# A change to a kernel

A Trainium2 kernel in Tile. Each change is traced through the code before it is run; then its result is given, and at the end why.

## The inputs

From the reference program:

~~~python
D_MODEL = 1024
BATCH = 1
SEQ = 2048
DEPTH = 1
DEC_BATCH = 1
DEC_SEQ = 32
PAST_LEN = 512
CHUNK = 64
Q_BLOCK = 128
D_MIX = 2 * D_MODEL
D_SSM = D_MIX // 2
D_ATTN = D_MIX - D_SSM
SSM_HEAD_DIM = 64
N_SSM_HEADS = D_SSM // SSM_HEAD_DIM
N_GROUPS = 2
D_STATE = 128
D_BC = N_GROUPS * D_STATE
CONV_W = 4
D_XBC = D_SSM + 2 * D_BC
ATTN_HEAD_DIM = 64
N_ATTN_HEADS = D_ATTN // ATTN_HEAD_DIM
ATTN_SCALE = ATTN_HEAD_DIM ** -0.5
ALPHA = (2 * DEPTH) ** 0.25
BETA = (8 * DEPTH) ** -0.25
LN_EPS = 1e-5
RMS_EPS = 1e-5
Z_SSM_END = D_SSM
XBC_END = Z_SSM_END + D_XBC
DT_END = XBC_END + N_SSM_HEADS
Q_END = DT_END + D_ATTN
K_END = Q_END + D_ATTN
V_END = K_END + D_ATTN
Z_ATTN_END = V_END + D_ATTN
D_IN_PROJ = Z_ATTN_END + N_ATTN_HEADS
kernel_name = 'hymba_ssd_fox_streaming_step'
_first_inputs = setup_inputs
_narrow_inputs = setup_inputs
~~~

The reference program's inputs, by name, type and shape:

~~~text
x_prompt: float32 [1, 2048, 1024]
x_sample: float32 [1, 32, 1024]
cache_k: float32 [1, 1, 512, 16, 64]
cache_v: float32 [1, 1, 512, 16, 64]
cache_logf: float32 [1, 1, 512, 16]
state_conv: float32 [1, 1, 3, 1536]
state_ssm: float32 [1, 1, 16, 64, 128]
w_in: float32 [1, 1024, 6688]
conv_w: float32 [1, 4, 1536]
conv_b: float32 [1, 1536]
dt_bias: float32 [1, 16]
a_log: float32 [1, 16]
d_skip: float32 [1, 16]
ssm_norm_w: float32 [1, 1024]
f_bias: float32 [1, 16]
w_out: float32 [1, 2048, 1024]
ln_g: float32 [1, 1024]
ln_b: float32 [1, 1024]
~~~

## The kernel

This version passes the check below.

~~~python
from contextlib import ExitStack
import concourse.bass as bass
import concourse.tile as tile
from concourse import mybir
from concourse._compat import with_exitstack
F32 = mybir.dt.float32
F32R = mybir.dt.float32r
BF16 = mybir.dt.bfloat16
AF = mybir.ActivationFunctionType
ALU = mybir.AluOpType
AX = mybir.AxisListType
PSUM = bass.MemoryType.PSUM
DRAM = bass.MemoryType.DRAM
NT = 2080
SEQ = 2048
ND = 32
TB = 512
BL = [(0, 384), (384, 384), (768, 384), (1152, 512), (1664, 416)]
PAST = 512
ALPHA = 2.0 ** 0.25
EPS = 1e-5
NEG = -1.0e30
SB, MB, PR, NV, UG, OFF, HB, LEAD, FS, UB, C1, C2, TB0, YB, XB, RR, EV, XS, X0, PS, TX, TW, WB, WV, PO = 4, 2, 5, 2, 300, 1000, 1.0, 20, 1, 2, 1, 2, 3, 4, 3, 4, 3000, 6, 1, 2, "GGGG", "V", 1, "GV", 2
H0 = 40
KB, K2B, VB, FB, QA, QB = 6, 5, 5, 4, 4, 3
@with_exitstack
def hymba_step(
    ctx: ExitStack,
    tc: tile.TileContext,
    xT, x, w_ch, w_fd, w_tok, w_out, conv_w, conv_b, conv0, fd_bias, a_log, fd_sign,
    norm_w, d_skip, ln_g, ln_b, ckT, cv, clfT, h0T, ident, tri, smask,
    y_o, kT_o, v_o, lf_o, conv_o, hp_o, hs_o,
):
    nc = tc.nc
    V, A, G, T, S = nc.vector, nc.scalar, nc.gpsimd, nc.tensor, nc.sync
    dr = ctx.enter_context(tc.tile_pool(name="dr", bufs=1, space=DRAM))
    cst = ctx.enter_context(tc.tile_pool(name="cst", bufs=1))
    def dram(name, shape):
        return dr.tile(shape, F32, name=name)
    qh_d = [dram(f"qh{p}", [128, SEQ]) for p in range(8)]
    ql_d = [dram(f"ql{p}", [128, SEQ]) for p in range(8)]
    kh_d = [dram(f"kh{p}", [128, SEQ]) for p in range(8)]
    kl_d = [dram(f"kl{p}", [128, SEQ]) for p in range(8)]
    za_d = [dram(f"za{p}", [128, NT]) for p in range(8)]
    xc_d = dram("xc", [12, 128, NT])
    zs_d = dram("zs", [NT, 1024])
    v_d = [dram(f"v{p}", [SEQ, 256]) for p in range(4)]
    vs_d = dram("vs", [ND, 1024])
    ya_d = [dram(f"ya{p}", [128, NT]) for p in range(8)]
    yh_d = [dram(f"yh{c}", [128, 8, 128]) for c in range(17)]
    yl_d = [dram(f"yl{c}", [128, 8, 128]) for c in range(17)]
    hp_d = [dram(f"hp{n}", [NT, 512]) for n in range(2)]
    sp_d = dram("sp", [32, NT])
    vv_d = dram("vv", [32, NT])
    fc_d = dram("fc", [16, SEQ])
    fs_d = dram("fs", [16, PAST + ND])
    cs_d = dram("cs", [16, NT])
    cl_d = dram("cl", [16, 17])
    fr_d = dram("fr", [16, 4])
    def const(name, shape, src, dtype=F32):
        t = cst.tile(shape, dtype, name=name)
        S.dma_start(t, src)
        return t
    pin = tc.keep_in_program_order
    strict = [False]
    def mm(*a, **k):
        ins = T.matmul(*a, **k)
        if strict[0]:
            pin(ins)
    def tp_(*a):
        ins = T.transpose(*a)
        if strict[0]:
            pin(ins)
    xp = ExitStack()
    stc = xp.enter_context(tc.tile_pool(name="stc", bufs=1))
    xpool = [xp.enter_context(tc.tile_pool(name=f"xp{b}", bufs=1)) for b in range(5)]
    wp = xp.enter_context(tc.tile_pool(name="wp", bufs=2))
    ps1 = xp.enter_context(tc.tile_pool(name="ps1", bufs=4, space=PSUM))
    xh, xl = [], []
    for b, (_, n) in enumerate(BL):
        xh.append(xpool[b].tile([128, 8, n], F32R, name=f"xh{b}"))
        xl.append(xpool[b].tile([128, 8, n], F32R, name=f"xl{b}"))
    def load_w(src, n, pool=None):
        pool = pool or wp
        hi = pool.tile([128, 8, n], F32R, tag="w_hi", name="w_hi")
        lo = pool.tile([128, 8, n], F32R, tag="w_lo", name="w_lo")
        m = 1024 // n
        for k in range(0, 8, m):
            raw = wp.tile([128, 1024], F32, tag="w_raw", name="w_raw", bufs=1)
            r = raw.rearrange("p (k c) -> p k c", c=n)
            S.dma_start(r, src[:, k:k + m, :])
            V.tensor_copy(hi[:, k:k + m, :], r)
            G.tensor_tensor(out=lo[:, k:k + m, :], in0=r, in1=hi[:, k:k + m, :].bitcast(F32), op=ALU.subtract)
        return hi, lo
    gr = tc.tile_pool(name="gp", bufs=1, side="right")
    gp = gr.__enter__()
    gq = tc.tile_pool(name="psg", bufs=2, space=PSUM)
    psg = gq.__enter__()
    cpx = tc.tile_pool(name="cp", bufs=3)
    cp = cpx.__enter__()
    xsx = tc.tile_pool(name="xst", bufs=XS)
    xst = xsx.__enter__()
    xsrc = xT.rearrange("(k p) t -> p k t", p=128)
    def load_x(b):
        t0, n = BL[b]
        m = 2 if b else X0
        for k in range(0, 8, m):
            ks = slice(k, k + m)
            raw = xst.tile([128, 2, TB], F32, name="x_raw")[:, 0:m, 0:n]
            S.dma_start(raw, xsrc[:, ks, t0:t0 + n])
            A.copy(xh[b][:, ks], raw)
            V.tensor_tensor(out=xl[b][:, ks], in0=raw, in1=xh[b][:, ks].bitcast(F32), op=ALU.subtract)
    W = 544
    w0 = load_w(w_fd, 128)
    load_x(0)
    sgn = gp.tile([128, 1], F32, name="sgn")
    S.dma_start(sgn, fd_sign)
    bia = gp.tile([128, 1], F32, name="bia")
    S.dma_start(bia, fd_bias)
    V.tensor_tensor(out=bia, in0=bia, in1=sgn, op=ALU.mult)
    wc0 = load_w(w_ch[0], 128)
    load_x(1)
    cw = const("cw", [128, 12, 4], conv_w)
    cb = const("cb", [128, 12], conv_b)
    c0 = const("c0", [128, 12, 3], conv0)
    cvo = cst.tile([128, 12, 6], F32, name="cvo")
    u = gp.tile([128, W], F32, name="u")
    def ch_mm(w, t0, n):
        hi, lo = w
        ps = ps1.tile([128, 512], F32, tag="ps", name="ps")
        b = [f for f, _ in BL].index(t0)
        for k in range(8):
            mm(ps[:, 0:n], lhsT=hi[:, k, :], rhs=xh[b][:, k, :], start=(k == 0), stop=False)
            mm(ps[:, 0:n], lhsT=hi[:, k, :], rhs=xl[b][:, k, :], start=False, stop=False)
            mm(ps[:, 0:n], lhsT=lo[:, k, :], rhs=xh[b][:, k, :], start=False, stop=(k == 7))
        return ps[:, 0:n]
    def conv_tile(c, w):
        xb = None
        for b, (t0, n) in enumerate(BL):
            ps = ch_mm(w, t0, n)
            prev, xb = xb, cp.tile([128, TB + 8], F32, name="xb")
            if b == 0:
                V.memset(xb[:, 0:3], 0.0)
            else:
                pn = BL[b - 1][1]
                V.tensor_copy(xb[:, 0:3], prev[:, pn:pn + 3])
            m, e = min(n, SEQ - t0), n
            A.copy(xb[:, 3:3 + m], ps[:, 0:m])
            if m < n:
                e = n + 3
                V.tensor_copy(xb[:, 3 + m:6 + m], c0[:, c, :])
                A.copy(xb[:, 6 + m:6 + n], ps[:, m:n])
                V.tensor_copy(cvo[:, c, 0:3], xb[:, m:m + 3])
                V.tensor_copy(cvo[:, c, 3:6], xb[:, e:e + 3])
            ac = cp.tile([128, TB + 4], F32, name="ac")
            V.tensor_scalar(out=ac[:, 0:e], in0=xb[:, 0:e], scalar1=cw[:, c, 0:1], scalar2=None,
                            op0=ALU.mult)
            for j in range(1, 4):
                V.scalar_tensor_tensor(out=ac[:, 0:e], in0=xb[:, j:j + e], scalar=cw[:, c, j:j + 1],
                                       in1=ac[:, 0:e], op0=ALU.mult, op1=ALU.add)
            A.activation(ac[:, 0:e], ac[:, 0:e], AF.Silu, bias=cb[:, c:c + 1])
            S.dma_start(xc_d[c, :, t0:t0 + m], ac[:, 0:m])
            if m < n:
                S.dma_start(xc_d[c, :, SEQ:NT], ac[:, m + 3:e])
            yield
    conv0_steps = conv_tile(0, wc0)
    for b, (t0, n) in enumerate(BL):
        ps = ch_mm(w0, t0, n)
        for r in range(5):
            f, e = max(t0, 512 * r), min(t0 + n, 512 * r + 512)
            if f < e:
                q = slice(32 * r, 32 * r + 32) if r < 4 else slice(0, 128)
                o = f - 512 * r + (512 if r == 4 else 0)
                A.activation(u[q, o:o + e - f], ps[q, f - t0:e - t0], AF.Identity, scale=sgn[q], bias=bia[q])
        if b + 2 < len(BL):
            load_x(b + 2)
        next(conv0_steps)
    next(conv0_steps, None)
    xsx.__exit__(None, None, None)
    g2x = tc.tile_pool(name="g2", bufs=1, side="right")
    g2 = g2x.__enter__()
    idf = const("idf", [128, 128], ident)
    trf = const("trf", [128, 128], tri)
    smf = gp.tile([64, 32], F32, name="smf")
    S.dma_start(smf, smask)
    idb = cst.tile([128, 128], BF16, name="idb")
    trb = cst.tile([128, 128], BF16, name="trb")
    trq = cst.tile([128, 128], BF16, name="trq")
    smb = cst.tile([64, 32], BF16, name="smb")
    V.tensor_copy(idb, idf)
    V.tensor_copy(smb, smf)
    pt = ps1.tile([128, 512], F32, tag="ps", name="pt")
    T.transpose(pt[:, 0:128], trf, idf)
    V.tensor_copy(trb, trf)
    V.tensor_copy(trq, pt[:, 0:128])
    nwt = const("nwt", [128, 8], norm_w)
    dsk = const("dsk", [128, 16], d_skip.to_broadcast([128, 16]))
    qs_s = cst.tile([128, 8, ND], F32, name="qs_s")
    ks_s = cst.tile([128, 8, ND], F32, name="ks_s")
    fcol = cst.tile([128, 16, 16], F32, name="fcol")
    frb = cst.tile([128, 16, 4], F32, name="frb")
    csc = stc.tile([128, 17, 16], F32, name="csc")
    dtc = stc.tile([128, 17, 16], F32, name="dtc")
    dte = stc.tile([128, 17, 16], F32, name="dte")
    ecs = stc.tile([128, 17, 16], F32, name="ecs")
    ecl = stc.tile([128, 16, 17], F32, name="ecl")
    def gates():
        alg = gp.tile([128, 1], F32, name="alg")
        S.dma_start(alg, a_log)
        A.activation(alg, alg, AF.Exp)
        V.tensor_scalar(out=alg, in0=alg, scalar1=-1.0, scalar2=None, op0=ALU.mult)
        e = gp.tile([128, W], F32, name="e")
        V.scalar_tensor_tensor(out=e, in0=u, scalar=-1.0, in1=u, op0=ALU.mult, op1=ALU.max)
        A.activation(e, e, AF.Exp, scale=-1.0)
        s = gp.tile([128, W], F32, name="s")
        V.tensor_scalar(out=s, in0=e, scalar1=2.0, scalar2=None, op0=ALU.add)
        V.reciprocal(s, s)
        V.tensor_tensor(out=s, in0=s, in1=e, op=ALU.mult)
        V.tensor_tensor(out=e, in0=s, in1=s, op=ALU.mult)
        po = gp.tile([128, W], F32, name="po")
        V.tensor_scalar(out=po, in0=e, scalar1=1.0 / 17, scalar2=None, op0=ALU.mult)
        for j in (15, 13, 11, 9, 7, 5, 3):
            V.scalar_tensor_tensor(out=po, in0=po, scalar=1.0 / j, in1=e, op0=ALU.add, op1=ALU.mult)
        V.scalar_tensor_tensor(out=po, in0=po, scalar=1.0, in1=s, op0=ALU.add, op1=ALU.mult)
        V.tensor_scalar(out=po, in0=po, scalar1=2.0, scalar2=None, op0=ALU.mult)
        V.scalar_tensor_tensor(out=po, in0=u, scalar=0.0, in1=po, op0=ALU.max, op1=ALU.add)
        V.tensor_scalar(out=s, in0=po, scalar1=alg, scalar2=None, op0=ALU.mult)
        for r in range(5):
            q = slice(32 * r, 32 * r + 32) if r < 4 else slice(0, 32)
            o = slice(0, 512) if r < 4 else slice(512, W)
            d = slice(512 * r, min(NT, 512 * r + 512))
            S.dma_start(sp_d[:, d], po[q, o])
            S.dma_start(vv_d[:, d], s[q, o])
            S.dma_start(lf_o[:, d], s[q, o][0:16])
        one = g2.tile([16, 1], F32, name="one")
        V.memset(one, 1.0)
        cl = g2.tile([16, 17], F32, name="cl")
        fr = g2.tile([16, 4], F32, name="fr")
        def scan(out, d, initial=0.0):
            V.tensor_tensor_scan(out=out, data0=one.to_broadcast([16, out.shape[1]]), data1=d, initial=initial,
                                 op0=ALU.mult, op1=ALU.add)
        def row(src, n, name):
            t = g2.tile([16, W], F32, tag="row", name=name, bufs=3)
            S.dma_start(t[:, 0:n], src)
            return t[:, 0:n]
        V.memset(csc, 0.0)
        V.memset(dtc, 0.0)
        last = 0.0
        fc = g2.tile([16, SEQ // 4], F32, name="fc")
        crr = g2.tile([16, 512], F32, name="crr")
        end = g2.tile([16, 1], F32, name="end")
        for r in range(5):
            n = 512 if r < 4 else ND
            d = slice(512 * r, 512 * r + n)
            if r < 4:
                lf = row(vv_d[0:16, d], n, "lf")
                scan(fc, lf, last)
                V.tensor_copy(end, fc[:, 511:512])
                last = end
                S.dma_start(fc_d[:, d], fc)
                V.tensor_copy(fr[:, r:r + 1], fc[:, 0:1])
            ad = row(vv_d[16:32, d], n, "ad")
            dt = row(sp_d[16:32, d], n, "dt")
            m = max(1, n // 128)
            for c in range(m):
                x_ = slice(128 * c, 128 * c + min(n, 128))
                scan(crr[:, x_], ad[:, x_])
                V.tensor_copy(cl[:, 4 * r + c:4 * r + c + 1], crr[:, x_.stop - 1:x_.stop])
            S.dma_start(cs_d[:, d], crr[:, 0:n])
            l = min(n, 128)
            for src, dst in ((crr, csc), (dt, dtc), (fc, fcol))[:3 if r < 4 else 2]:
                ps = psg.tile([128, 512], F32, tag="pg", name="pg")
                for c in range(m):
                    T.transpose(ps[0:l, c * 16:c * 16 + 16], src[:, c * 128:c * 128 + l], idf[0:16, 0:16])
                V.tensor_copy(dst[0:l, 4 * r:4 * r + m, :],
                              ps[0:l, 0:16 * m].rearrange("p (c h) -> p c h", h=16))
        S.dma_start(fr_d, fr)
        S.dma_start(frb, fr_d.rearrange("h g -> (h g)").unsqueeze(0).to_broadcast([128, 64]))
        lfs = row(clfT, PAST, "lfs")
        fs = g2.tile([16, W], F32, name="fs")
        scan(fs[:, 0:PAST], lfs)
        lfn = row(vv_d[0:16, SEQ:NT], ND, "lfn")
        V.tensor_copy(end, fs[:, PAST - 1:PAST])
        scan(fs[:, PAST:W], lfn, end)
        S.dma_start(fs_d, fs)
        S.dma_start(cl_d, cl)
        S.dma_start(ecl, cl_d.rearrange("h c -> (h c)").unsqueeze(0).to_broadcast([128, 272]))
        V.tensor_tensor(out=dte, in0=ecl.rearrange("p h c -> p c h"), in1=csc, op=ALU.subtract)
        A.activation(dte, dte, AF.Exp)
        V.tensor_tensor(out=dte, in0=dte, in1=dtc, op=ALU.mult)
        A.activation(ecs, csc, AF.Exp)
        A.activation(ecl, ecl, AF.Exp)
    gates()
    for c in range(1, 12):
        for _ in conv_tile(c, load_w(w_ch[c], 128)):
            pass
    cpx.__exit__(None, None, None)
    S.dma_start(conv_o.rearrange("(c p) j -> p c j", p=128), cvo)
    g2x.__exit__(None, None, None)
    gr.__exit__(None, None, None)
    gq.__exit__(None, None, None)
    with tc.tile_pool(name="tp", bufs=2) as tp, tc.tile_pool(name="wt", bufs=2, side="right") as wtp:
        for i in range(8):
            hi, lo = load_w(w_tok[i], 256, wtp)
            for t in range(17):
                t0 = t * 128 if t < 16 else NT - 128
                ps = ps1.tile([128, 512], F32, tag="ps", name="ps")[:, 0:256]
                b = max(q for q in range(5) if BL[q][0] <= t0)
                a = slice(t0 - BL[b][0], t0 - BL[b][0] + 128)
                for k in range(8):
                    T.matmul(ps, lhsT=xh[b][:, k, a], rhs=hi[:, k, :], start=(k == 0), stop=False)
                    T.matmul(ps, lhsT=xh[b][:, k, a], rhs=lo[:, k, :], start=False, stop=False)
                    T.matmul(ps, lhsT=xl[b][:, k, a], rhs=hi[:, k, :], start=False, stop=(k == 7))
                r = slice(0, 128) if t < 16 else slice(96, 128)
                ts = slice(t * 128, min(NT, t * 128 + 128))
                o = tp.tile([128, 256], F32, name="o")
                if i < 4:
                    A.activation(o[r], ps[r], AF.Silu)
                    S.dma_start(zs_d[ts, i * 256:i * 256 + 256], o[r])
                else:
                    j = i - 4
                    A.copy(o[r], ps[r])
                    S.dma_start(v_o[ts, j * 256:j * 256 + 256], o[r])
                    if t == 16:
                        S.dma_start(vs_d[:, j * 256:j * 256 + 256], o[r])
                        continue
                    S.dma_start(v_d[j][ts], o[r])
    sx = ExitStack()
    sp = sx.enter_context(tc.tile_pool(name="sp", bufs=1, side="right"))
    pss = sx.enter_context(tc.tile_pool(name="pss", bufs=4, space=PSUM, side="right"))
    hst = sp.tile([128, 1024], F32, name="hst")
    def ssd_half(c, g):
        L = 128 if c < 16 else ND
        t0 = c * 128
        gs = slice(512 * g, 512 * g + 512)
        hs = slice(8 * g, 8 * g + 8)
        def ps_():
            return pss.tile([128, 512], F32, tag="ss", name="ss_ps")
        def v3(t):
            return t[0:L].rearrange("p (h d) -> p h d", d=64)
        def bc(v):
            return v[0:L, c, hs].unsqueeze(2).to_broadcast([L, 8, 64])
        xt = sp.tile([128, 4, 128], F32, tag="xt", name="xt", bufs=2)[:, :, 0:L]
        S.dma_start(xt, xc_d[4 * g:4 * g + 4, :, t0:t0 + L].rearrange("i p t -> p i t"))
        xb = sp.tile([128, 2, 128], F32, tag="xb", name="xbc", bufs=2)[:, :, 0:L]
        S.dma_start(xb, xc_d[8 + g:12:2, :, t0:t0 + L].rearrange("i p t -> p i t"))
        bT, cT = xb[:, 0, :], xb[:, 1, :]
        wt = sp.tile([128, 8, 128], F32, tag="wt", name="wt", bufs=2)[0:L, :, 0:L]
        S.dma_start(wt, cs_d[hs, t0:t0 + L].unsqueeze(0).to_broadcast([L, 8, L]))
        for h in range(8):
            V.scalar_tensor_tensor(out=wt[:, h], in0=wt[:, h], scalar=csc[0:L, c, 8 * g + h:8 * g + h + 1],
                                   in1=trf[0:L, 0:L], op0=ALU.subtract, op1=ALU.add)
        A.activation(wt, wt, AF.Exp)
        yield
        zc = sp.tile([128, 512], F32, tag="zc", name="zc")
        S.dma_start(zc[0:L], zs_d[t0:t0 + L, gs])
        pc = ps_()
        mm(pc[0:L, 0:L], lhsT=bT, rhs=cT, start=True, stop=True)
        tp_(pc[0:L, 128:256], bT, idf)
        V.tensor_tensor(out=wt, in0=wt, in1=pc[0:L, 0:L].unsqueeze(1).to_broadcast([L, 8, L]), op=ALU.mult)
        bt = sp.tile([128, 128], F32, tag="bt", name="bt")
        A.copy(bt[0:L], pc[0:L, 128:256])
        px = ps_()
        for i in range(4):
            tp_(px[0:L, i * 128:i * 128 + 128], xt[:, i, :], idf)
        xs = sp.tile([128, 512], F32, tag="xs", name="xs", bufs=2)
        xd = sp.tile([128, 512], F32, tag="xd", name="xd")
        xe = sp.tile([128, 512], F32, tag="xe", name="xe")
        A.copy(xs[0:L], px[0:L])
        G.tensor_tensor(out=v3(xd), in0=v3(xs), in1=bc(dtc), op=ALU.mult)
        V.tensor_tensor(out=v3(xe), in0=v3(px), in1=bc(dte), op=ALU.mult)
        G.tensor_tensor(out=v3(xs), in0=v3(xs), in1=dsk[0:L, hs].unsqueeze(2).to_broadcast([L, 8, 64]),
                        op=ALU.mult)
        yield
        yv = sp.tile([128, 512], F32, tag="yv", name="yv", bufs=2)
        add = xs
        if c > 0:
            py = ps_()
            mm(py[0:L], lhsT=cT, rhs=hst[:, gs], start=True, stop=True)
            V.tensor_tensor(out=v3(yv), in0=v3(py), in1=bc(ecs), op=ALU.mult)
            G.tensor_tensor(out=yv[0:L], in0=yv[0:L], in1=xs[0:L], op=ALU.add)
            add = yv
        pd = ps_()
        for h in range(8):
            mm(pd[0:L, 64 * h:64 * h + 64], lhsT=wt[:, h], rhs=xd[0:L, 64 * h:64 * h + 64],
                     start=True, stop=True)
        V.tensor_tensor(out=yv[0:L], in0=pd[0:L], in1=add[0:L], op=ALU.add)
        G.tensor_tensor(out=yv[0:L], in0=yv[0:L], in1=zc[0:L], op=ALU.mult)
        ph = ps_()
        mm(ph, lhsT=bt[0:L], rhs=xe[0:L], start=True, stop=True)
        if c > 0:
            h3 = hst[:, gs].rearrange("p (h d) -> p h d", d=64)
            G.tensor_tensor(out=h3, in0=h3, in1=ecl[:, hs, c].unsqueeze(2).to_broadcast([128, 8, 64]),
                            op=ALU.mult)
            V.tensor_tensor(out=hst[:, gs], in0=ph, in1=hst[:, gs], op=ALU.add)
        else:
            V.tensor_copy(hst[:, gs], ph)
        ss = sp.tile([128, 3], F32, tag="ss", name="ss", bufs=2)
        m, r, q = ss[0:L, 0:1], ss[0:L, 1:2], ss[0:L, 2:3]
        A.activation(xd[0:L], yv[0:L], AF.Square, accum_out=m)
        V.tensor_scalar(out=m, in0=m, scalar1=1.0 / 512, scalar2=EPS, op0=ALU.mult, op1=ALU.add)
        A.activation(r, m, AF.Ln)
        A.activation(r, r, AF.Exp, scale=-0.5)
        V.tensor_tensor(out=q, in0=r, in1=r, op=ALU.mult)
        V.tensor_tensor(out=q, in0=q, in1=m, op=ALU.mult)
        V.tensor_scalar(out=q, in0=q, scalar1=-0.5, scalar2=1.5, op0=ALU.mult, op1=ALU.add)
        V.tensor_tensor(out=r, in0=r, in1=q, op=ALU.mult)
        A.activation(yv[0:L], yv[0:L], AF.Copy, scale=r)
        yield
        pq = ps_()
        for i in range(4):
            tp_(pq[:, 128 * i:128 * i + L], yv[0:L, 128 * i:128 * i + 128], idf[0:L, 0:L])
        p4 = pq.rearrange("p (i t) -> p i t", t=128)[:, :, 0:L]
        yh = sp.tile([128, 4, 128], F32R, tag="yh", name="yh")[:, :, 0:L]
        yl = sp.tile([128, 4, 128], F32R, tag="yl", name="yl")[:, :, 0:L]
        V.tensor_tensor(out=yh, in0=p4, in1=nwt[:, 4 * g:4 * g + 4].unsqueeze(2).to_broadcast([128, 4, L]),
                        op=ALU.mult)
        for i in range(4):
            V.scalar_tensor_tensor(out=yl[:, i], in0=p4[:, i], scalar=nwt[:, 4 * g + i:4 * g + i + 1],
                                   in1=yh[:, i].bitcast(F32), op0=ALU.mult, op1=ALU.subtract)
        S.dma_start(yh_d[c][:, 4 * g:4 * g + 4, 0:L], yh.bitcast(F32))
        S.dma_start(yl_d[c][:, 4 * g:4 * g + 4, 0:L], yl.bitcast(F32))
        if c == 15:
            S.dma_start(hp_o[:, gs], hst[:, gs])
            S.dma_start(hst[:, gs], h0T[:, gs])
        if c == 16:
            S.dma_start(hs_o[:, gs], hst[:, gs])
        yield
    halves = [ssd_half(c, g) for c in range(17) for g in range(2)]
    def ssd_step(k):
        n, late_part = divmod(k, 2)
        for m in (n, n - 1) if late_part else (n + 1, n):
            if 0 <= m < 34:
                next(halves[m])
    with tc.tile_pool(name="qp", bufs=2) as qp:
        def tile_q(p, ps, t0, n):
            m = min(n, SEQ - t0)
            h = qp.tile([128, TB], F32R, name="h")
            l = qp.tile([128, TB], F32R, name="l")
            A.activation(h[:, 0:n], ps, AF.Copy, scale=0.125)
            V.scalar_tensor_tensor(out=l[:, 0:n], in0=ps, scalar=0.125, in1=h[:, 0:n].bitcast(F32), op0=ALU.mult,
                                   op1=ALU.subtract)
            if m < n:
                A.activation(qs_s[:, p, :], ps[:, m:n], AF.Copy, scale=0.125)
            S.dma_start(qh_d[p][:, t0:t0 + m], h[:, 0:m].bitcast(F32))
            S.dma_start(ql_d[p][:, t0:t0 + m], l[:, 0:m].bitcast(F32))
        def tile_k(p, ps, t0, n):
            m = min(n, SEQ - t0)
            f = qp.tile([128, TB], F32, name="f", bufs=1)
            h = qp.tile([128, TB], F32R, name="h")
            l = qp.tile([128, TB], F32R, name="l")
            A.copy(f[:, 0:n], ps)
            A.copy(h[:, 0:n], ps)
            V.tensor_tensor(out=l[:, 0:n], in0=ps, in1=h[:, 0:n].bitcast(F32), op=ALU.subtract)
            if m < n:
                V.tensor_copy(ks_s[:, p, :], f[:, m:n])
            S.dma_start(kT_o[p * 128:p * 128 + 128, t0:t0 + n], f[:, 0:n])
            S.dma_start(kh_d[p][:, t0:t0 + m], h[:, 0:m].bitcast(F32))
            S.dma_start(kl_d[p][:, t0:t0 + m], l[:, 0:m].bitcast(F32))
        def tile_z(p, ps, t0, n):
            f = qp.tile([128, TB], F32, name="f", bufs=1)
            A.activation(f[:, 0:n], ps, AF.Silu)
            S.dma_start(za_d[p][:, t0:t0 + n], f[:, 0:n])
        def tiles(jobs, p, hook=None):
            ws = [load_w(w_ch[12 + 8 * i + p], 128) for i, _ in jobs]
            for t0, n in BL:
                for w, (_, fn) in zip(ws, jobs):
                    if hook:
                        hook()
                    ps = ch_mm(w, t0, n)
                    with tc.high_priority(offset=EV if p == 7 else 0):
                        fn(p, ps, t0, n)
        cnt = [0, 0]
        def hook():
            cnt[0] += 1
            while cnt[1] < 70 and H0 + cnt[1] * HB <= cnt[0]:
                ssd_step(cnt[1])
                cnt[1] += 1
        strict[0] = True
        qk = [(0, tile_q), (1, tile_k)]
        for p in range(8):
            tiles([(2, tile_z)], p, hook)
        next(halves[0])
        A.preload_act_table_set("natural_log_exp_and_others")
        for p in range(7):
            tiles(qk[0:1], p, hook)
            tiles(qk[1:2], p, hook)
        while cnt[1] < 70:
            ssd_step(cnt[1])
            cnt[1] += 1
        sx.close()
        ex = tc.tile_pool(name="ep", bufs=1, side="right")
        ep = ex.__enter__()
        px = tc.tile_pool(name="pm", bufs=MB, space=PSUM, side="right")
        pmx = px.__enter__()
        tiles(qk, 7)
        k2t = [ep.tile([66, 2, 512], F32R, name=f"k2{i}") for i in range(K2B)]
        with tc.high_priority(offset=2 * OFF):
            for i in range(K2B):
                V.memset(k2t[i][64:66].bitcast(F32), 1.0)
    xp.close()
    p2 = ExitStack()
    a0 = p2.enter_context(tc.tile_pool(name="a0", bufs=1))
    aq = p2.enter_context(tc.tile_pool(name="aq", bufs=1))
    ap = p2.enter_context(tc.tile_pool(name="ap", bufs=1))
    fx = tc.tile_pool(name="af", bufs=1, side="right")
    af = fx.__enter__()
    pa = p2.enter_context(tc.tile_pool(name="pa", bufs=1, space=PSUM))
    def heads(src):
        return src.rearrange("(h d) t -> d h t", h=2)
    def load_k(p, c):
        cs = slice(512 * c, 512 * c + 512)
        k = a0.tile([128, 2, 512], F32R, tag="k", name="k", bufs=KB)
        S.dma_start(k[0:64].bitcast(F32), heads(kh_d[p][:, cs]))
        S.dma_start(k[64:128].bitcast(F32), heads(kl_d[p][:, cs]))
        return k
    def load_k2(p, c):
        k2 = k2t[(4 * p + c) % K2B]
        S.dma_start(k2[0:64].bitcast(F32), heads(kh_d[p][:, 512 * c:512 * c + 512]))
        return k2
    with tc.high_priority(offset=PO * OFF):
        k1 = load_k(0, 0)
    one = aq.tile([128, 64], F32, name="one")
    G.memset(one, 1.0)
    fbi = aq.tile([128, 4, 16, 16], F32, name="fbi")
    for g in range(4):
        V.tensor_tensor(out=fbi[:, g], in0=frb[:, :, g].unsqueeze(1).to_broadcast([128, 16, 16]), in1=fcol,
                        op=ALU.subtract)
    fr8 = aq.tile([8, 8, 4], F32, name="fr8")
    for hh in range(2):
        S.dma_start(fr8[4 * hh:4 * hh + 4],
                    fr_d.rearrange("(p h) g -> h p g", h=2)[hh:hh + 1].to_broadcast([4, 8, 4]))
    V.tensor_scalar(out=fr8, in0=fr8, scalar1=-1.0, scalar2=None, op0=ALU.mult)
    def load_v(p, c):
        va = ap.tile([128, 4, 128], F32, tag="va", name="va", bufs=VB)
        S.dma_start(va, v_d[p // 2][512 * c:512 * c + 512, 128 * (p % 2):128 * (p % 2) + 128]
                    .rearrange("(b t) d -> t b d", t=128))
        return va
    def load_f(p, c):
        fb = a0.tile([128, 2, 512], F32, tag="fb", name="fb", bufs=FB)
        S.dma_start(fb, fc_d[2 * p:2 * p + 2, 512 * c:512 * c + 512].unsqueeze(0).to_broadcast([128, 2, 512]))
        return fb
    def load_q(p, g):
        qa = a0.tile([128, 2, 512], F32R, tag="qa", name="qa", bufs=QA)
        for i in range(2):
            S.dma_start(qa[64 * i:64 * i + 64].bitcast(F32), heads(qh_d[p][:, 512 * g:512 * g + 512]))
        return qa
    def maxima(p, g, qa, ks, fbs, slot):
        mx = a0.tile([128, 2, 4, 4], F32, tag="mx", name="mx", bufs=2)
        for c in range(g + 1):
            for r in range(4):
                n = 512 if c < g else 128 * (r + 1)
                for hh in range(2):
                    ps = pmx.tile([128, 512], F32, tag="mp", name="mp")
                    mm(ps[:, 0:n], lhsT=qa[:, hh, 128 * r:128 * r + 128], rhs=ks[c][:, hh, 0:n],
                             start=True, stop=(c < g))
                    if c == g:
                        mm(ps[:, n - 128:n], lhsT=idb, rhs=trq, start=False, stop=True)
                    jk = a0.tile([128, 512], BF16, tag="jk", name="jk", bufs=1)
                    V.tensor_tensor_reduce(out=jk[:, 0:n], in0=ps[:, 0:n], in1=fbs[c][:, hh, 0:n],
                                           op0=ALU.subtract, op1=ALU.max, scale=1.0,
                                           scalar=-3.0e38 if c == 0 else mx[:, hh, r, c - 1:c],
                                           accum_out=mx[:, hh, r, c:c + 1])
                yield
        def turn():
            qb = aq.tile([66, 2, 512], F32R, tag="qb", name="qb", bufs=QB)
            S.dma_start(qb[0:64].bitcast(F32), heads(ql_d[p][:, 512 * g:512 * g + 512]))
            slot.append(qb)
            pm = pmx.tile([128, 512], F32, tag="mp", name="pm")
            tp_(pm[0:8, 0:128], mx[:, :, :, g], idf)
            mr = aq.tile([8, 128], F32, tag="mr", name="mr", bufs=2)
            pin(A.activation(mr, pm[0:8, 0:128], AF.Identity, scale=-1.0, bias=fr8[:, p, g:g + 1]))
            return mr
        def split(mr):
            mh = aq.tile([8, 2, 128], F32R, tag="mh", name="mh", bufs=2)
            pin(A.copy(mh[:, 0], mr))
            pin(G.tensor_tensor(out=mh[:, 1], in0=mr, in1=mh[:, 0].bitcast(F32), op=ALU.subtract))
            for hh in range(2):
                for i in range(2):
                    S.dma_start(slot[0][64 + i:65 + i, hh, :].bitcast(F32), mh[4 * hh:4 * hh + 4, i].bitcast(F32))
        chores.append([clock[0] + C1, turn, clock[0] + C2, split, slot, None])
    chores, clock = [], [0]
    def do_chores(slot=None):
        for x in chores:
            while len(x) > 2 and (x[0] <= clock[0] or x[-2] is slot):
                x[-1] = x[1]() if len(x) == 6 else x[1](x[-1])
                del x[:2]
        while chores and len(chores[0]) == 2:
            chores.pop(0)
    def values(p, g, qa, ks, slot, k2s, vas):
        do_chores(slot)
        qb = slot[0]
        po = pa.tile([128, 512], F32, tag="po", name="po", bufs=1)
        acc = af.tile([128, 2, 512], F32, tag="acc", name="acc", bufs=2)
        nb = 4 * g + 4
        pend = []
        def pv():
            for _ in range(NV):
                j, o, prs = pend.pop(0)
                for hh in range(2):
                    mm(po[64 * hh:64 * hh + 64, o], lhsT=vas[j // 4][:, j % 4, 64 * hh:64 * hh + 64],
                             rhs=prs[hh][:, o], start=(j == 0), stop=(j == nb - 1))
        prev = None
        for j in range(nb):
            c = max(0, j - 4 * g) * 128
            o = slice(c, 512)
            diag = j >= 4 * g
            js = slice(128 * (j % 4), 128 * (j % 4) + 128)
            prs = []
            for hh in range(2):
                h = 2 * p + hh
                ps = pa.tile([128, 512], F32, tag="s", name="s", bufs=SB)
                mm(ps[:, o], lhsT=ks[j // 4][:, hh, js], rhs=qa[:, hh, o], start=True, stop=False)
                mm(ps[:, o], lhsT=k2s[j // 4][:, hh, js], rhs=qb[:, hh, o], start=False, stop=not diag)
                if diag:
                    mm(ps[:, c:c + 128], lhsT=idb, rhs=trb, start=False, stop=True)
                pr = ap.tile([128, 512], F32, tag=f"pr{hh}", name="pr", bufs=PR)
                A.activation(pr[:, o], ps[:, o], AF.Exp, bias=fbi[:, g, j, h:h + 1])
                E = V if hh and j % 2 else G
                if j == 0 and g == 0:
                    E.tensor_copy(acc[:, hh], pr)
                elif j == 1 and g:
                    E.tensor_tensor(out=acc[:, hh], in0=pr, in1=prev[hh], op=ALU.add)
                elif j:
                    E.tensor_tensor(out=acc[:, hh, o], in0=acc[:, hh, o], in1=pr[:, o], op=ALU.add)
                prs.append(pr)
            prev = prs
            pend.append((j, o, prs))
            if len(pend) > NV + 1:
                pv()
            yield
        while pend:
            pv()
        gs = slice(512 * g, 512 * g + 512)
        oz = af.tile([128, 512], F32, tag="oz", name="oz", bufs=2)
        A.copy(oz, po)
        def total():
            ps = pmx.tile([128, 512], F32, tag="mp", name="sum")
            for hh in range(2):
                mm(ps[64 * hh:64 * hh + 64], lhsT=one, rhs=acc[:, hh], start=True, stop=True)
            rb = af.tile([128, 512], F32, tag="rb", name="rb", bufs=1)
            pin(V.reciprocal(rb, ps))
            z = af.tile([128, 512], F32, tag="z", name="z", bufs=1)
            pin(S.dma_start(z, za_d[p][:, gs]))
            return z, rb
        def scale(zr):
            z, rb = zr
            pin(G.tensor_tensor(out=z, in0=z, in1=rb, op=ALU.mult))
            pin(G.tensor_tensor(out=oz, in0=oz, in1=z, op=ALU.mult))
            pin(S.dma_start(ya_d[p][:, gs], oz))
        late.append([None, lambda: None, total, scale])
    late = []
    def finish_steps():
        for x in late:
            f = x.pop(1)
            x[0] = f(x[0]) if f.__code__.co_argcount else f()
        late[:] = [x for x in late if len(x) > 1]
    def sample_pair(p):
        K = PAST + ND
        kt = ap.tile([128, K], F32, tag="s_k", name="s_k")
        S.dma_start(kt[:, 0:PAST], ckT[128 * p:128 * p + 128, :])
        G.tensor_copy(kt[:, PAST:K], ks_s[:, p, :])
        vv = ap.tile([128, 5, 128], F32, tag="s_v", name="s_v")
        S.dma_start(vv[:, 0:4, :], cv[:, 128 * p:128 * p + 128].rearrange("(b t) c -> t b c", t=128))
        S.dma_start(vv[0:ND, 4, :], vs_d[:, 128 * p:128 * p + 128])
        fb = ap.tile([64, K], F32, tag="s_f", name="s_f")
        for hh in range(2):
            S.dma_start(fb[32 * hh:32 * hh + 32, :],
                        fs_d[2 * p + hh:2 * p + hh + 1, :].to_broadcast([32, K]))
        zz = ap.tile([128, ND], F32, tag="s_z", name="s_z")
        S.dma_start(zz, za_d[p][:, SEQ:NT])
        qq = ap.tile([128, 64], F32, tag="s_q", name="s_q")
        G.memset(qq, 0.0)
        G.tensor_copy(qq[0:64, 0:32], qs_s[0:64, p, :])
        G.tensor_copy(qq[64:128, 32:64], qs_s[64:128, p, :])
        st = ap.tile([64, 4], F32, tag="s_st", name="s_st")
        yield
        for o, n in ((0, PAST), (PAST, ND)):
            ps = pa.tile([128, 512], F32, tag="s", name="s_s", bufs=SB)
            k = slice(o, o + n)
            mm(ps[0:64, 0:n], lhsT=qq, rhs=kt[:, k], start=True, stop=o == 0)
            if o:
                mm(ps[0:64, 0:n], lhsT=idb[0:64, 0:64], rhs=smb, start=False, stop=True)
            V.tensor_tensor_reduce(out=fb[:, k], in0=ps[0:64, 0:n], in1=fb[:, k], op0=ALU.subtract, op1=ALU.max,
                                   scale=1.0, scalar=st[:, 1:2] if o else -3.0e38,
                                   accum_out=st[:, 0:1] if o else st[:, 1:2])
        V.tensor_scalar(out=st[:, 0:1], in0=st[:, 0:1], scalar1=-1.0, scalar2=None, op0=ALU.mult)
        A.activation(fb, fb, AF.Exp, bias=st[:, 0:1], accum_out=st[:, 2:3])
        V.reciprocal(st[:, 3:4], st[:, 2:3])
        V.tensor_scalar(out=fb, in0=fb, scalar1=st[:, 3:4], scalar2=None, op0=ALU.mult)
        yield
        pt = pmx.tile([128, 512], F32, tag="mp", name="t_s")
        for b in range(5):
            n = 128 if b < 4 else ND
            tp_(pt[0:n, 64 * b:64 * b + 64], fb[:, 128 * b:128 * b + n], idf[0:64, 0:64])
        pe = ap.tile([128, 5, 64], F32, tag="s_p", name="s_p")
        A.copy(pe[:, 0:4, :], pt[:, 0:256].rearrange("p (b q) -> p b q", q=64))
        A.copy(pe[0:ND, 4, :], pt[0:ND, 256:320])
        yield
        po = pmx.tile([128, 512], F32, tag="mp", name="po_s")
        for b in range(5):
            n = 128 if b < 4 else ND
            mm(po[:, 0:64], lhsT=vv[0:n, b, :], rhs=pe[0:n, b, :], start=(b == 0), stop=(b == 4))
        yo = ap.tile([128, ND], F32, tag="s_y", name="s_y")
        for hh in range(2):
            hd = slice(64 * hh, 64 * hh + 64)
            V.tensor_tensor(out=yo[hd], in0=po[hd, 32 * hh:32 * hh + 32], in1=zz[hd], op=ALU.mult)
        S.dma_start(ya_d[p][:, SEQ:NT], yo)
    def split_w(pool, hi, lo, src, E=G):
        raw = pool.tile([128, src.shape[1] * src.shape[2]], F32, tag="raw", name="raw")
        r = raw.rearrange("p (k c) -> p k c", c=src.shape[2])
        S.dma_start(r, src)
        V.tensor_copy(hi, r)
        E.tensor_tensor(out=lo, in0=r, in1=hi.bitcast(F32), op=ALU.subtract)
    def load_y(t, q, yr, pool, bufs):
        L = 128 if t < 16 else ND
        yh = pool.tile([128, 4, 128], F32R, tag="yh", name="yh", bufs=bufs)
        yl = pool.tile([128, 4, 128], F32R, tag="yl", name="yl", bufs=bufs)
        if L < 128:
            G.memset(yr, 0.0)
        for p in range(4):
            S.dma_start(yr[:, p, 0:L], ya_d[4 * q + p][:, 128 * t:128 * t + L])
        A.copy(yh, yr)
        V.tensor_tensor(out=yl, in0=yr, in1=yh.bitcast(F32), op=ALU.subtract)
        return yh, yl
    wx = tc.tile_pool(name="wq", bufs=1, side="right")
    wq = wx.__enter__()
    def ssm_proj():
        ws = []
        def next_w():
            n, k = divmod(len(ws), 8)
            if n < 2:
                wh = wq.tile([128, 1, 512], F32R, tag="wh", name="wh", bufs=8 + WB)
                wl = wq.tile([128, 1, 512], F32R, tag="wl", name="wl", bufs=8 + WB)
                split_w(wq, wh, wl, w_out[:, k:k + 1, 512 * n:512 * n + 512], V if WV[n] == "V" else G)
                ws.append((wh[:, 0], wl[:, 0]))
        for n in range(2):
            for t in range(17):
                if n == 0 and t in (0, 15):
                    for _ in range(WB):
                        next_w()
                L = 128 if t < 16 else ND
                ts = slice(128 * t, 128 * t + L)
                xr = wq.tile([128, 512], F32, tag="ux", name="ux", bufs=1)
                ps = pa.tile([128, 512], F32, tag="u", name="u", bufs=1)
                hl = []
                for q in range(2):
                    r = []
                    for nm, d in (("uh", yh_d), ("ul", yl_d)):
                        y = wq.tile([128, 4, 128], F32R, tag=nm, name=nm, bufs=UB)
                        if L < 128:
                            G.memset(y.bitcast(F32), 0.0)
                        S.dma_start(y[:, :, 0:L].bitcast(F32), d[t][:, 4 * q:4 * q + 4, 0:L])
                        r.append(y)
                    hl.append(r)
                yield
                for k in range(8):
                    yh, yl = hl[k // 4]
                    wh, wl = ws[8 * n + k]
                    mm(ps, lhsT=yh[:, k % 4], rhs=wh, start=(k == 0), stop=False)
                    mm(ps, lhsT=yh[:, k % 4], rhs=wl, start=False, stop=False)
                    mm(ps, lhsT=yl[:, k % 4], rhs=wh, start=False, stop=(k == 7))
                    if n == 0 and (t == 0 and k + WB < 8 or t == 16):
                        next_w()
                    if k < 7:
                        yield
                A.copy(xr[0:L], ps[0:L])
                S.dma_start(hp_d[n][ts], xr[0:L])
    steps = [(p, g) for p in range(8) for g in range(4)]
    queue = []
    def max_stream():
        ks, fbs = [k1], [load_f(0, 0)]
        for i, (p, g) in enumerate(steps):
            if g < 3:
                nk, nf = load_k(p, g + 1), load_f(p, g + 1)
            elif p < 7:
                nk, nf = load_k(p + 1, 0), load_f(p + 1, 0)
            qa, slot = load_q(p, g), []
            queue.append((p, g, qa, list(ks), slot))
            yield from maxima(p, g, qa, ks, fbs, slot)
            if g < 3:
                ks, fbs = ks + [nk], fbs + [nf]
            else:
                ks, fbs = [nk], [nf]
    def val_stream():
        k2s, vas = [load_k2(0, 0)], [load_v(0, 0)]
        for i, (p, g) in enumerate(steps):
            if g < 3:
                nk, nv = load_k2(p, g + 1), load_v(p, g + 1)
            elif p < 7:
                nk, nv = load_k2(p + 1, 0), load_v(p + 1, 0)
            yield from values(*queue.pop(0), k2s, vas)
            if g < 3:
                k2s, vas = k2s + [nk], vas + [nv]
            else:
                k2s, vas = [nk], [nv]
            yield i
    def sample_pairs():
        for p in range(8):
            yield from sample_pair(p)
            yield
    units, done, prep, samples = ssm_proj(), 0, None, sample_pairs()
    ms = max_stream()
    strict[0] = False
    hi = tc.high_priority(offset=OFF)
    hi.__enter__()
    for _ in range(LEAD):
        next(ms)
        clock[0] += 1
        do_chores()
        for _ in range(2):
            next(units)
            done += 1
    strict[0] = True
    n = 0
    for i in val_stream():
        if i is None:
            next(ms, None)
            n += 1
            clock[0] += 1
            do_chores()
            while done < min(272, 2 * LEAD + n * (272 - 2 * LEAD) // UG):
                next(units, None)
                done += 1
            if n % 40 in (5, 9, 13, 17):
                next(samples)
            if n % FS == 0:
                finish_steps()
            if prep and n % PS == 0:
                next(prep, None)
            continue
        hi.__exit__(None, None, None)
        if i == 30:
            for _ in units:
                pass
            wx.__exit__(None, None, None)
            w3x = tc.tile_pool(name="w3", bufs=1, side="right")
            w3 = w3x.__enter__()
            w3h, w3l = [], []
            ysf = []
            def prepare():
                for k in range(4):
                    w3h.append(w3.tile([128, 1024], F32R, name=f"w3h{k}"))
                    w3l.append(w3.tile([128, 1024], F32R, name=f"w3l{k}"))
                    split_w(w3, w3h[k].unsqueeze(1), w3l[k].unsqueeze(1), w_out[:, 8 + k:9 + k, :],
                            V if TX[k] == "V" else G)
                    yield
                for t in range(TB0):
                    yr = w3.tile([128, 1024], F32, tag="raw", name="yr")[:, 0:512]
                    ysf.append(load_y(t, 0, yr.rearrange("p (k t) -> p k t", k=4), w3, TB0))
                    yield
            prep = prepare()
        hi = tc.high_priority(offset=OFF)
        hi.__enter__()
    strict[0] = False
    for _ in prep:
        pass
    while late:
        finish_steps()
    hi.__exit__(None, None, None)
    p2.close()
    px.__exit__(None, None, None)
    with tc.tile_pool(name="op", bufs=1) as op, tc.tile_pool(name="p3", bufs=4, space=PSUM) as p3:
        def load_yt(t, q):
            return load_y(t, q, op.tile([128, 4, 128], F32, tag="yr", name="yr", bufs=RR), op, YB)
        def half(ps, y, q, cols=(0, 1)):
            yh, yl = y
            for i in range(4):
                k = 4 * q + i
                for n in cols:
                    ns = slice(512 * n, 512 * n + 512)
                    T.matmul(ps[:, ns], lhsT=yh[:, i], rhs=w3h[k][:, ns], start=(k == 0), stop=False)
                    T.matmul(ps[:, ns], lhsT=yh[:, i], rhs=w3l[k][:, ns], start=False, stop=False)
                    T.matmul(ps[:, ns], lhsT=yl[:, i], rhs=w3h[k][:, ns], start=False, stop=(k == 7))
        def norm(t, ps):
            L = 128 if t < 16 else ND
            ts = slice(128 * t, 128 * t + L)
            xr = op.tile([128, 1024], F32, tag="xr", name="xr", bufs=XB)
            for n in range(2):
                S.dma_start(xr[0:L, 512 * n:512 * n + 512], hp_d[n][ts, :])
            xi = op.tile([128, 1024], F32, tag="xi", name="xi", bufs=1)
            S.dma_start(xi[0:L], x[ts, :])
            V.scalar_tensor_tensor(out=xr[0:L], in0=xi[0:L], scalar=ALPHA, in1=xr[0:L], op0=ALU.mult, op1=ALU.add)
            st = op.tile([128, 2, 6], F32, tag="st", name="st3", bufs=2)
            for n in range(2):
                ns = slice(512 * n, 512 * n + 512)
                V.tensor_tensor(out=xr[0:L, ns], in0=ps[0:L, ns], in1=xr[0:L, ns], op=ALU.add)
                V.bn_stats(st[0:L, n, :], xr[0:L, ns])
            mv = op.tile([128, 4], F32, tag="mv", name="mv", bufs=2)
            V.bn_aggr(mv[0:L, 0:2], st[0:L])
            V.tensor_scalar(out=mv[0:L, 2:3], in0=mv[0:L, 1:2], scalar1=EPS, scalar2=None, op0=ALU.add)
            A.activation(mv[0:L, 2:3], mv[0:L, 2:3], AF.Sqrt)
            V.reciprocal(mv[0:L, 2:3], mv[0:L, 2:3])
            V.scalar_tensor_tensor(out=mv[0:L, 3:4], in0=mv[0:L, 0:1], scalar=-1.0, in1=mv[0:L, 2:3],
                                   op0=ALU.mult, op1=ALU.mult)
            for e, ns in ((V, slice(0, 512)), (G, slice(512, 1024))) if t == 15 else ((G, slice(0, 1024)),):
                A.activation(xr[0:L, ns], xr[0:L, ns], AF.Identity, scale=mv[0:L, 2:3], bias=mv[0:L, 3:4])
                e.tensor_tensor(out=xr[0:L, ns], in0=xr[0:L, ns], in1=lg[0:L, ns], op=ALU.mult)
                e.tensor_tensor(out=xr[0:L, ns], in0=xr[0:L, ns], in1=lb[0:L, ns], op=ALU.add)
                S.dma_start(y_o[ts, ns], xr[0:L, ns])
        for k in range(4, 8):
            w3h.append(op.tile([128, 1024], F32R, name=f"w3h{k}"))
            w3l.append(op.tile([128, 1024], F32R, name=f"w3l{k}"))
            split_w(w3, w3h[k].unsqueeze(1), w3l[k].unsqueeze(1), w_out[:, 8 + k:9 + k, :], V if TW[k % len(TW)] == "V" else G)
        lg = op.tile([128, 1024], F32, name="lg")
        S.dma_start(lg, ln_g.to_broadcast([128, 1024]))
        lb = op.tile([128, 1024], F32, name="lb")
        S.dma_start(lb, ln_b.to_broadcast([128, 1024]))
        first = range(TB0)
        pss3 = [p3.tile([128, 1024], F32, tag="po3", name="po3") for t in first]
        for t in first:
            half(pss3[t], ysf[t], 0)
        for t in [*first, 16, *range(TB0, 16)]:
            if t in first:
                ps = pss3[t]
                half(ps, load_yt(t, 1), 1)
            else:
                ps = p3.tile([128, 1024], F32, tag="po3", name="po3")
                ys = [load_yt(t, q) for q in range(2)]
                for cols in ((0,), (1,)) if t == 15 else ((0, 1),):
                    for q in range(2):
                        half(ps, ys[q], q, cols)
            norm(t, ps)
    w3x.__exit__(None, None, None)
    fx.__exit__(None, None, None)
    ex.__exit__(None, None, None)
_OUTS = [("y", (2080, 1024)), ("kT", (1024, 2080)), ("v", (2080, 1024)), ("lf", (16, 2080)),
         ("conv", (1536, 6)), ("hp", (128, 1024)), ("hs", (128, 1024))]
def _layout(inp):
    import numpy as np
    c = np.ascontiguousarray
    a = {}
    x = np.concatenate([inp["x_prompt"][0], inp["x_sample"][0]], 0)
    a["xT"] = c(x.T)
    a["x"] = x
    w = inp["w_in"][0].reshape(8, 128, -1).transpose(1, 0, 2)
    ch = [w[:, :, 1024 + 128 * i:1152 + 128 * i] for i in range(12)]
    for s in (2576, 3600, 5648):
        ch += [w[:, :, s + 128 * i:s + 128 * i + 128] for i in range(8)]
    a["w_ch"] = np.stack(ch)
    a["w_fd"] = np.concatenate([w[:, :, 6672:6688], w[:, :, 2560:2576]] * 4, 2)
    a["w_tok"] = np.stack([w[:, :, s + 256 * i:s + 256 * i + 256] for s in (0, 4624) for i in range(4)])
    a["w_out"] = c(inp["w_out"][0].reshape(16, 128, 1024).transpose(1, 0, 2))
    a["conv_w"] = c(inp["conv_w"][0].reshape(4, 12, 128).transpose(2, 1, 0))
    a["conv_b"] = c(inp["conv_b"][0].reshape(12, 128).T)
    a["conv0"] = c(inp["state_conv"][0, 0].reshape(3, 12, 128).transpose(2, 1, 0))
    a["fd_bias"] = c(np.concatenate([inp["f_bias"][0], inp["dt_bias"][0]] * 4)[:, None])
    z = np.zeros(16, np.float32)
    a["a_log"] = c(np.concatenate([z, inp["a_log"][0]] * 4)[:, None])
    a["fd_sign"] = c(np.concatenate([z - 1, z + 1] * 4)[:, None])
    a["norm_w"] = c(inp["ssm_norm_w"][0].reshape(8, 128).T)
    a["d_skip"] = c(inp["d_skip"][0][None])
    a["ln_g"] = c(inp["ln_g"][0][None])
    a["ln_b"] = c(inp["ln_b"][0][None])
    a["ckT"] = c(inp["cache_k"][0, 0].reshape(512, 1024).T)
    a["cv"] = c(inp["cache_v"][0, 0].reshape(512, 1024))
    a["clfT"] = c(inp["cache_logf"][0, 0].T)
    a["h0T"] = c(inp["state_ssm"][0, 0].transpose(2, 0, 1).reshape(128, 1024))
    a["ident"] = np.eye(128, dtype=np.float32)
    i = np.arange(128)
    a["tri"] = np.where(i[:, None] > i[None, :], np.float32(NEG), np.float32(0))
    a["smask"] = np.where(i[None, :32] > i[:64, None] % 32, np.float32(NEG), np.float32(0))
    return {k: c(v) for k, v in a.items()}
def kernel(**inputs):
    import numpy as np
    import concourse.bacc as bacc
    from concourse.bass_utils import run_bass_kernel_spmd
    arrays = _layout({k: np.asarray(v) for k, v in inputs.items()})
    nc = bacc.Bacc("TRN2", target_bir_lowering=False, num_devices=1)
    args = [nc.dram_tensor(f"in_{n}", a.shape, mybir.dt.from_np(a.dtype), kind="ExternalInput").ap()
            for n, a in arrays.items()]
    args += [nc.dram_tensor(f"out_{n}", s, F32, kind="ExternalOutput").ap() for n, s in _OUTS]
    with tile.TileContext(nc, schedule_with_timeline_sim=True) as tc:
        hymba_step(tc, *args)
    r = run_bass_kernel_spmd(nc, [{f"in_{n}": a for n, a in arrays.items()}], core_ids=[0])
    o = {n: r.results[0][f"out_{n}"] for n, _ in _OUTS}
    def heads(a):
        return a.reshape(1, 1, -1, 16, 64)
    def state(a):
        return np.ascontiguousarray(a.reshape(128, 16, 64).transpose(1, 2, 0))[None, None]
    k = np.ascontiguousarray(o["kT"].T)
    lf = np.ascontiguousarray(o["lf"].T)[None, None]
    cn = np.ascontiguousarray(o["conv"].T)[None, None]
    return (o["y"][None, :2048], o["y"][None, 2048:],
            heads(k[:2048]), heads(o["v"][:2048]), lf[:, :, :2048], cn[:, :, :3], state(o["hp"]),
            heads(k[2048:]), heads(o["v"][2048:]), lf[:, :, 2048:], cn[:, :, 3:], state(o["hs"]))
~~~

## The check

Each version is built for the chip and then run in the instruction-level simulator with its race detector on. The run must end, and the outputs must be finite and agree with the reference within bounds. A version can fail by a data race, a semaphore race, a deadlock, NaN or inf, wrong values, a read of memory that it has not written, or a refusal by the build. The simulator fills memory that was never written with NaN and refuses most reads of bytes that still belong to an earlier tile. Tile gives a tile its slot at its first write; tiles of one tag take their slots in the order in which the code first writes them, while other ready work may be reordered; a deadlock over slots is found when the kernel is built.

## Change 1, to the kernel above

~~~diff
--- before.py
+++ after.py
@@ -5,6 +5,7 @@
 from concourse._compat import with_exitstack
 F32 = mybir.dt.float32
 F32R = mybir.dt.float32r
+I32 = mybir.dt.int32
 BF16 = mybir.dt.bfloat16
 AF = mybir.ActivationFunctionType
 ALU = mybir.AluOpType
@@ -20,8 +21,8 @@
 ALPHA = 2.0 ** 0.25
 EPS = 1e-5
 NEG = -1.0e30
-SB, MB, PR, NV, UG, OFF, HB, LEAD, FS, UB, C1, C2, TB0, YB, XB, RR, EV, XS, X0, PS, TX, TW, WB, WV, PO = 4, 2, 5, 2, 300, 1000, 1.0, 20, 1, 2, 1, 2, 3, 4, 3, 4, 3000, 6, 1, 2, "GGGG", "V", 1, "GV", 2
-H0 = 40
+SB, MB, PR, NV, UG, OFF, HB, LEAD, FS, UB, C1, C2, TB0, YB, XB, RR, EV, XS, X0, PS, TX, TW, WB, WV, PO = 4, 2, 5, 2, 300, 1000, 1.1, 20, 1, 2, 1, 2, 3, 4, 3, 4, 3000, 6, 1, 2, "GGGG", "V", 1, "GV", 2
+H0 = 34
 KB, K2B, VB, FB, QA, QB = 6, 5, 5, 4, 4, 3
 @with_exitstack
 def hymba_step(
@@ -395,16 +396,17 @@
             V.tensor_tensor(out=hst[:, gs], in0=ph, in1=hst[:, gs], op=ALU.add)
         else:
             V.tensor_copy(hst[:, gs], ph)
-        ss = sp.tile([128, 3], F32, tag="ss", name="ss", bufs=2)
-        m, r, q = ss[0:L, 0:1], ss[0:L, 1:2], ss[0:L, 2:3]
+        ss = sp.tile([128, 4], F32, tag="ss", name="ss", bufs=2)
+        m, r, q, a = (ss[0:L, j:j + 1] for j in range(4))
         A.activation(xd[0:L], yv[0:L], AF.Square, accum_out=m)
+        V.tensor_scalar(out=q, in0=m, scalar1=-0.5 / 512, scalar2=-0.5 * EPS, op0=ALU.mult, op1=ALU.add)
         V.tensor_scalar(out=m, in0=m, scalar1=1.0 / 512, scalar2=EPS, op0=ALU.mult, op1=ALU.add)
-        A.activation(r, m, AF.Ln)
-        A.activation(r, r, AF.Exp, scale=-0.5)
-        V.tensor_tensor(out=q, in0=r, in1=r, op=ALU.mult)
-        V.tensor_tensor(out=q, in0=q, in1=m, op=ALU.mult)
-        V.tensor_scalar(out=q, in0=q, scalar1=-0.5, scalar2=1.5, op0=ALU.mult, op1=ALU.add)
-        V.tensor_tensor(out=r, in0=r, in1=q, op=ALU.mult)
+        V.tensor_scalar(out=r.bitcast(I32), in0=m.bitcast(I32), scalar1=1, scalar2=None, op0=ALU.logical_shift_right)
+        V.tensor_scalar(out=r.bitcast(I32), in0=r.bitcast(I32), scalar1=-1.0, scalar2=float(0x5F3759DF), op0=ALU.mult,
+                        op1=ALU.add)
+        for _ in range(4):
+            V.scalar_tensor_tensor(out=a, in0=r, scalar=r, in1=q, op0=ALU.mult, op1=ALU.mult)
+            V.scalar_tensor_tensor(out=r, in0=a, scalar=1.5, in1=r, op0=ALU.add, op1=ALU.mult)
         A.activation(yv[0:L], yv[0:L], AF.Copy, scale=r)
         yield
         pq = ps_()
@@ -481,7 +483,6 @@
         for p in range(8):
             tiles([(2, tile_z)], p, hook)
         next(halves[0])
-        A.preload_act_table_set("natural_log_exp_and_others")
         for p in range(7):
             tiles(qk[0:1], p, hook)
             tiles(qk[1:2], p, hook)
~~~

### Trace

1. Hunks in order.
 - `I32 = mybir.dt.int32`: a new dtype name.
 - `HB` goes from 1.0 to 1.1 and `H0` from 40 to 34. Both set when `hook` calls `ssd_step`, and so the program order of the `ssd_half` stages and of every tile they allocate from `sp` and `pss`.
 - `ss` grows to four columns, and `m, r, q, a` name them. The Ln/Exp start is replaced by a shift, an integer-typed subtraction and four Newton passes on VectorE.
 - `A.preload_act_table_set(...)` is removed.

2. `I32` and its uses. `logical_shift_right` with scalar 1 on `m.bitcast(I32)` is a raw-bit operation, and the Trainium skill's page on DVE scalar operands says logical shifts are exact on the 32-bit lane. The second `tensor_scalar` is arithmetic. Int32 converts to fp32, becomes -x + 0x5F3759DF, and is converted back. Values near 1.6e9 lose about six or seven low bits, a relative error far below the seed's 3.4%. Operands are SBUF, 4 bytes wide and [L,1]. Nothing printed forbids them.

3. Newton values. `q = m*(-0.5/512) - 0.5*EPS` comes before `m` is overwritten, so it reads the raw sum and equals -0.5 times the mean plus eps. Each pass computes `a = r*r*q`, then `r = (a+1.5)*r`. Errors go 3.4e-2, about 1.7e-3, about 4e-6, then fp32 rounding. Every column is written before its first read: `m` by `accum_out`, `q` by the first `tensor_scalar`, `r` by the shift, `a` in the loop. The arithmetic is sound. Dependencies between neighbouring VectorE operations are tracked by Tile through the tile accesses.

4. Removed preload. The remaining functions in the loop are Exp, Square, Copy and Silu. The Trainium skill's ScalarE page says a compiler pass places a load before each activation that needs one. With H0 = 34, Silu and Exp now interleave, which costs time. No wait goes with the removed line.

5. Now the schedule. `hook` is called once per block per `tiles` call. The z pass has 8 × 5 = 40 calls, and only afterwards comes `next(halves[0])`.
 - Before: `40 + k*1.0 <= cnt[0]` first holds at call 40, for k = 0 only. The hand-written `next(halves[0])` therefore runs right after step 0.
 - After: `34 + 1.1*k <= cnt[0]`. k=0 at call 34, k=1 (35.1) at 36, k=2 (36.2) at 37, k=3 (37.3) at 38, k=4 (38.4) at 39, k=5 (39.5) at 40. k=6 needs 40.6, so it is too late.
 
 Six steps run before the hand-written `next`.

6. Who advances which half? `for m in (n, n - 1) if late_part else (n + 1, n)`. Half m is advanced at k = 2m-2, 2m, 2m+1 and 2m+3. For m=0 the first does not exist, and the hand-written `next` supplies the missing advance. Total advances per half remain four, so no `StopIteration` arises. The order differs:
 - Before: k0: h1 s1, h0 s1; by hand: h0 s2; k1: h0 s3; k2: h2 s1, h1 s2; k3: h1 s3, h0 s4.
 - After: k0: h1 s1, h0 s1; k1: h0 s2; k2: h2 s1, h1 s2; k3: h1 s3, h0 s3; k4: h3 s1, h2 s2; k5: h2 s3, h1 s4; by hand: h0 s4.
 
 Half 0 is one stage late throughout the prologue.

7. Does data still flow in order? Half 2 (c=1, g=0) reads `hst[:, gs]` in stage 3 at k5, and half 0 writes it in stage 3 at k3. That is fine. `yh_d` writes go to distinct chunks or columns. Values do not suffer from the new order.

8. Do the slots suffer? Pool `sp` is `bufs=1`. In stage 2, `xd = sp.tile([128, 512], F32, tag="xd", name="xd")` has no `bufs`, so there is one slot. Its writer is `G.tensor_tensor(out=v3(xd), ...)` in stage 2. Its readers are the eight matmuls into `pd` in stage 3, `rhs=xd[0:L, ...]`, and `A.activation(xd[0:L], yv[0:L], AF.Square, ...)` later in stage 3. `zc`, `xe` and `bt` are likewise single-slot, written in stage 2 and last used in stage 3.

 New order: h0's `xd` is first written at k1 and takes the slot. h1's `xd` is first written at k2 (h1 s2). It must wait until h0's `xd` is released, which needs h0's stage 3. That stage stands in k3 after h1's stage 3.

9. Can h0 s3 be pulled ahead of h1 s3? `strict[0] = True` is set before the z pass, and `mm` then calls `pin(ins)`, which is `tc.keep_in_program_order`. The TensorE order in k3 is h1's `pd` matmuls, h1's `ph`, then h0's `pd` matmuls. h1's `pd` matmuls read h1's `xd`. The chain closes:
 - h1 `pd` matmul waits for h1's `xd` write;
 - that write waits for the slot held by h0's `xd`;
 - release waits for h0's `pd` matmuls;
 - those are pinned behind h1's `pd` matmul.
 
 That is a cycle with no freedom in it.

10. Would it close without the pin? `yv` is first written in stage 3, h1's before h0's in code order. h1's `yv` needs h1's `pd`, and thus h1's `xd`. h0's `yv` follows h1's in its tag, and h0's Square needs h0's `yv` before `xd` is freed. The cycle exists again. Single-slot `zc` gives a third: h1's `zc` load needs h0's `zc` freed by the G multiply in h0 s3.

11. Against the former order: h0 s3 at k1 came before h1 s2 at k2, so `xd` was freed before it was claimed. In the steady state, half m-1's stage 3 (k=2m-1) precedes half m's stage 2 (k=2m). The fault is only at half 0 against half 1, but every build meets it.

12. Briefly the rest: `wt` has two slots, and h2 s1 at k2 claims a third while h1 and h0 hold both until k3. That alone is a delay for DMA, VectorE and ScalarE work that could be reordered, but it rests on the same blocked stage 3. The wider `ss` adds 4 bytes per partition to the tile, which the padding to 32 bytes absorbs.

13. Weighing. The reciprocal-root rewrite appears legal and accurate, and the preload removal costs time only. A refusal of an integer operand stays a small possibility. The slot cycle on `xd`, with the same shape on `zc`, holds on every schedule because the matmul order is pinned and the tag order is fixed. The forecast is that slot scheduling finds a deadlock at build.

Verdict before the run: it deadlocks (chance of passing: 4 in 100).

### Result

The version deadlocked.

~~~text
DeadlockException: Deadlock detected!
Tile wt_8035 (needed by I-8036, InstDMACopy from kernel.py::350) is waiting for a slot of tag 'wt' (without tag= or offset=, a tile's tag is its name) of pool 'sp' (bufs=2); all of that tag's slots are held by wt_7895, wt_7910.
Tile zc_8046 (needed by I-8047, InstDMACopy from kernel.py::357) is waiting for a slot of tag 'zc' (without tag= or offset=, a tile's tag is its name) of pool 'sp' (bufs=1); all of that tag's slots are held by zc_7983.
Tile w_raw_9048 (needed by I-9049, InstDMACopy from kernel.py::92) is waiting for a slot of tag 'w_raw' (without tag= or offset=, a tile's tag is its name) of pool 'wp' (bufs=1); all of that tag's slots are held by w_raw_8703.
Tile xd_8060 (needed by I-8063, InstTensorTensor from kernel.py::371) is waiting for a slot of tag 'xd' (without tag= or offset=, a tile's tag is its name) of pool 'sp' (bufs=1); all of that tag's slots are held by xd_7997.
Tile xe_8061 (needed by I-8064, InstTensorTensor from kernel.py::372) is waiting for a slot of tag 'xe' (without tag= or offset=, a tile's tag is its name) of pool 'sp' (bufs=1); all of that tag's slots are held by xe_7998.
Tile xt_8342 (needed by I-8343, InstDMACopy from kernel.py::345) is waiting for a slot of tag 'xt' (without tag= or offset=, a tile's tag is its name) of pool 'sp' (bufs=2); all of that tag's slots are held by xt_8031, xt_8182.
Tile xbc_8344 (needed by I-8345, InstDMACopy from kernel.py::347) is waiting for a slot of tag 'xb' of pool 'sp' (bufs=2); all of that tag's slots are held by xbc_8033, xbc_8184.
Tile bt_8052 (needed by I-8053, InstTensorCopy from kernel.py::363) is waiting for a slot of tag 'bt' (without tag= or offset=, a tile's tag is its name) of pool 'sp' (bufs=1); all of that tag's slots are held by bt_7989.
[cut]
~~~

## Trying a fix

Steps 6, 8 and 9 find this fault: xd_8060, half 1's, waits for xd_7997, half 0's; zc_8046, xe_8061 and bt_8052 match. The hand-written advance must follow step 0 wherever hook reaches it, so it belongs in ssd_step.

~~~diff
--- before.py
+++ after.py
@@ -435,4 +435,6 @@
             if 0 <= m < 34:
                 next(halves[m])
+        if k == 0:
+            next(halves[0])
     with tc.tile_pool(name="qp", bufs=2) as qp:
         def tile_q(p, ps, t0, n):
@@ -483,5 +485,4 @@
         for p in range(8):
             tiles([(2, tile_z)], p, hook)
-        next(halves[0])
         for p in range(7):
             tiles(qk[0:1], p, hook)
~~~

Half 0 reaches stage 2 straight after step 0 and stage 3 in step 1, before half 1's stage 2 in step 2, as in the passing version. Each half still gets four advances and no tile is added. What stays untried includes the interleaving of steps 1 to 5 with the last z tiles. Neither side holds a slot against the other, so a pass is likely. Chance of passing: 88 in 100.

The patched version passed the check.

The pass confirms that the early stage order was the fault. The patch cures it, keeps `HB` at 1.1, `H0 = 34`, the reciprocal root and the missing preload, and adds no dependency or tile; it was not run on a chip. The cause overstates "must follow step 0": an advance before step 0, or between steps 1 and 2, also puts half 0's stage 3 ahead of half 1's stage 2. Neither was run.

## Why change 1 failed

Rule, from the code and the task's slot rule: a one-slot tile must be freed before the next of its tag is first written, and matmuls under `strict[0]` keep program order. Before the change, `H0 = 40` with `HB` 1.0 let only k=0 run in the 40 hook calls before `next(halves[0])`; k=1 would have needed call 41. That coincidence of counts protected the one-slot tiles.

On a chip. The build stops while the instructions are being ordered, so no program exists and nothing reaches a chip.

The trace in hindsight. The trace's forecast was right, by the real cause; steps 6, 8 and 9 decide it.

Step 10 is false at "Single-slot `zc` gives a third", and step 13 repeats it with "the same shape on `zc`". Half 0's `zc` is freed by its G multiply, which waits on half 1's `pd` and so on `xd`, but, `xd` aside, on nothing that needs half 1's `zc`; `zc` alone closes no cycle. The further cycles are `xe` and `bt`, which close through the pinned `ph` matmuls and which step 8 named without following. Step 8 also lists the Square among the readers of `xd`; `xd` is that activation's output, so the Square overwrites it, and holds the slot all the same.

The patched version keeps the reciprocal root and the missing preload, so the doubt of step 13 about an integer operand is settled for build and simulator. No step rests on left-out lines.

To carry over. When a threshold moves the steps of software-pipelined generators across a hand-written `next`, list the stage order again and look for a tile whose last access now stands after the first write of the tile that takes its slot. That is a deadlock only if the last access waits for that write, for example through data, tag order or pinned matmuls; `zc` alone is a case where it does not.
